# A change to a kernel

A Trainium2 kernel in Tile. Each change is traced through the code before it is run; then its result is given, and at the end why.

## The inputs

From the reference program:

~~~python
D_MODEL = 1024
BATCH = 1
SEQ = 1024
DEPTH = 2
GRID_W = 64
CTX_LEN = 256
EPS = 1e-6
F_GROUPS = 4
F_GROUP_DIM = D_MODEL // 16
F_WIDTH = F_GROUPS * F_GROUP_DIM
M_HEADS = 4
M_HEAD_DIM = 3 * D_MODEL // 32
M_WIDTH = M_HEADS * M_HEAD_DIM
M_CHUNK = 64
K_CONV = 5
A_HEADS = 4
A_NOPE = 64
A_ROPE = 32
A_V = 3 * D_MODEL // 32
A_WIDTH = A_HEADS * A_V
Q_LORA = D_MODEL // 4
KV_LORA = D_MODEL // 8
Q_BLOCK = 128
ROPE_THETA = 10000.0
MLP_HIDDEN = 4 * D_MODEL
IN_WIDTHS = (F_WIDTH, M_WIDTH, M_WIDTH, M_WIDTH, M_WIDTH, 4 * M_HEADS, Q_LORA, KV_LORA, A_ROPE)
IN_WIDTH = F_WIDTH + 4 * M_WIDTH + 4 * M_HEADS + Q_LORA + KV_LORA + A_ROPE
MIX_WIDTH = F_WIDTH + M_WIDTH + A_WIDTH
kernel_name = "hybrid_fourier_mlstm_mla_dit_block"
_drawn_inputs = setup_inputs
def setup_inputs(seed: int = 0) -> dict:
    key = jax.random.key(seed)
    ks = jax.random.split(key, 24)
    nrm = lambda k, shape, s: jax.random.normal(k, shape, jnp.float32) * s
    gain = lambda k, shape: 1.0 + 0.02 * jax.random.normal(k, shape, jnp.float32)
    f_bias = jnp.linspace(3.0, 6.0, M_HEADS, dtype=jnp.float32)
    z = jnp.zeros((M_HEADS,), jnp.float32)
    gate_base = jnp.concatenate([z, f_bias, z, f_bias])
    return {
        "x": nrm(ks[0], (BATCH, SEQ, D_MODEL), 1.0),
        "c": nrm(ks[1], (BATCH, D_MODEL), 1.0),
        "ctx": nrm(ks[2], (BATCH, CTX_LEN, D_MODEL), 1.0),
        "c_ctx": nrm(ks[3], (D_MODEL,), 1.0),
        "w_mod": nrm(ks[4], (DEPTH, D_MODEL, 6 * D_MODEL), 0.5 * D_MODEL ** -0.5),
        "b_mod": nrm(ks[5], (DEPTH, 6 * D_MODEL), 0.01),
        "g_norm1": gain(ks[6], (DEPTH, D_MODEL)),
        "g_norm2": gain(ks[7], (DEPTH, D_MODEL)),
        "w_in": nrm(ks[8], (DEPTH, D_MODEL, IN_WIDTH), D_MODEL ** -0.5),
        "b_gates": gate_base[None, :] + nrm(ks[9], (DEPTH, 4 * M_HEADS), 0.1),
        "conv_qk": nrm(ks[10], (DEPTH, K_CONV, 2 * M_WIDTH), K_CONV ** -0.5),
        "g_mlstm": gain(ks[11], (DEPTH, M_WIDTH)),
        "g_q_norm": gain(ks[12], (DEPTH, Q_LORA)),
        "g_kv_norm": gain(ks[13], (DEPTH, KV_LORA)),
        "w_uq": nrm(ks[14], (DEPTH, Q_LORA, A_HEADS * (A_NOPE + A_ROPE)), Q_LORA ** -0.5),
        "w_ukv": nrm(ks[15], (DEPTH, KV_LORA, A_HEADS * (A_NOPE + A_V)), KV_LORA ** -0.5),
        "w_out": nrm(ks[16], (DEPTH, MIX_WIDTH, D_MODEL), MIX_WIDTH ** -0.5),
        "w_up": nrm(ks[17], (DEPTH, D_MODEL, MLP_HIDDEN), D_MODEL ** -0.5),
        "w_down": nrm(ks[18], (DEPTH, MLP_HIDDEN, D_MODEL), MLP_HIDDEN ** -0.5),
        "g_final": gain(ks[19], (D_MODEL,)),
    }
def setup_inputs(seed=0):
    import zlib
    import numpy as np
    out = dict(_drawn_inputs(seed))
    spreads = {}
    factors = {'ctx': 3.681,
     'g_norm1': 8.0,
     'g_norm2': 4.488,
     'g_mlstm': 8.0,
     'g_q_norm': 8.0,
     'g_kv_norm': 8.0,
     'g_final': 2.858}
    for name, (base, spread) in spreads.items():
        noise = np.random.default_rng([zlib.crc32(name.encode()), seed]).standard_normal(out[name].shape)
        drawn = base * np.exp(spread * noise) if base else spread * noise
        out[name] = __import__('jax').numpy.asarray(drawn.astype(out[name].dtype))
    for name, factor in factors.items():
        out[name] = (out[name] * factor).astype(out[name].dtype)
    return out
~~~

## The kernel

This version passes the check below. Parts that the changes do not touch are left out, as marked.

~~~python
import concourse.bass as bass
import concourse.tile as tile
from concourse import mybir
F32 = mybir.dt.float32
F32R = mybir.dt.float32r
I32 = mybir.dt.int32
AF = mybir.ActivationFunctionType
ALU = mybir.AluOpType
AX = mybir.AxisListType
PSUM = bass.MemoryType.PSUM
D = 1024
NL = 1024
NCX = 256
NT = NL + NCX
EPS = 1e-6
HID = 4096
BLK = [(0, 512, 0), (512, 512, 0), (1024, 256, 1)]
V_C, V_BM, V_G1, V_G2, V_GF, V_CV, V_GM, V_GQ, V_GK, V_BG = 0, 16, 112, 128, 144, 152, 212, 218, 222, 224
NV = 226
# ... lines 20 to 22 left out
def build(tc, A, out, dbg=None):
    nc = tc.nc
    uid = [0]
    def nm(s):
        uid[0] += 1
        return f"{s}_{uid[0]}"
# ... lines 29 to 35 stand in the diff
        def __init__(self):
            self.l = []
        def __call__(self, name, bufs=1, side="left", space=None):
            kw = dict(name=nm(name), bufs=bufs, reuse_waits="tile")
            if space is not None:
                kw["space"] = space
            else:
                kw["side"] = side
            cm = tc.tile_pool(**kw)
            p = cm.__enter__()
            keep.append(p)
            self.l.append(cm)
            return p
        def close(self):
            for cm in reversed(self.l):
                cm.__exit__(None, None, None)
            self.l = []
    V, S, G, PE = nc.vector, nc.scalar, nc.gpsimd, nc.tensor
    def f32(ap):
        return ap.bitcast(F32)
    dram = Pools()
    dp = dram("dram", space=bass.MemoryType.DRAM)
    def DT(name, shape):
        return T(dp, shape, F32, tag=name)
    cpool = Pools()
    cst = cpool("const")
    ident = T(cst, [128, 128], tag="cst")
    nc.sync.dma_start(ident, A["cst"][:, :128])
    vec = T(cst, [128, NV], tag="vec")
# ... lines 65 to 67 left out
    modT = [T(cst, [128, 2, 48], tag=f"mod{l}") for l in range(2)]
    Gm = [[T(cst, [128, 2, 8], tag=f"G{l}{i}") for i in range(2)] for l in range(2)]
    gmh = T(cst, [128, 6], tag="gmh")
    V.tensor_scalar(gmh, vec[:, V_GM:V_GM + 6], 0.5, None, ALU.mult)
    cs = T(cst, [128, 8, 32], tag="cs")
    kcol = T(cst, [128, 4], tag="kcol")
    V.memset(kcol[:, 1:2], 2.282174203884313)
    def mm3(ps, lh, ll, rh, rl, first, last):
        PE.matmul(ps, lh, rh, start=first, stop=False)
        PE.matmul(ps, lh, rl, start=False, stop=False)
        PE.matmul(ps, ll, rh, start=False, stop=last)
# ... lines 79 to 89 stand in the diff
        V.tensor_scalar(hv, v, -0.5, None, ALU.mult)
        V.tensor_scalar(y.bitcast(I32), v.bitcast(I32), -0.5, 1597463007.0, ALU.mult, ALU.add)
        t = T(pool, [128, 16], tag="rs_t")[:rows, :n]
        for _ in range(3):
            V.tensor_tensor(t, y, y, ALU.mult)
            V.tensor_tensor(t, t, hv, ALU.mult)
            V.scalar_tensor_tensor(y, t, 1.5, y, ALU.add, ALU.mult)
    def rstd_bcast(ss, n, width, pool, psp, tag):
# ... lines 98 to 106 left out
        pb = T(psp, [128, 512], tag=tag)
        for t in range(nt):
            sl = slice(t * 128, (t + 1) * 128)
# ... lines 110 to 112 left out
    xs = [DT(f"xs{b}", [128, 8, BLK[b][1]]) for b in range(3)]
    dq = DT("dq", [384, NT])
    dk = DT("dk", [384, NT])
    dv = DT("dv", [NT, 768])
    du = DT("du", [256, NT])
    dg_ = DT("dgt", [16, NT])
    dA = DT("dA", [104, 1])
    dB = DT("dB", [104, 1])
    dmb = DT("dmb", [80, 1])
    dnu = DT("dnu", [80, 1])
    ddc = DT("ddc", [1, 80])
    dM = DT("dM", [104, 128])
# ... lines 125 to 147 stand in the diff
            sc = modT[l][:, w, 8 + 24 * i:16 + 24 * i]
            V.scalar_tensor_tensor(Gm[l][i][:, w], sc, 1.0, vec[:, (V_G1, V_G2)[i] + 8 * l:(V_G1, V_G2)[i] + 8 * l + 8],
                                   ALU.add, ALU.mult)
    def accum_ss(ss, x, j, pool, n):
        if j == 0:
            S.activation(ss[:, :n], x, AF.Square)
        else:
            sq = T(pool, [128, 512], tag="sq")
            S.activation(sq[:, :n], x, AF.Square)
            G.tensor_tensor(ss[:, :n], ss[:, :n], sq[:, :n], ALU.add)
    def modulate(l, i, b, xt, ss, h, pool, psp, tag):
# ... lines 159 to 177 stand in the diff
    th = T(wk, [128, 16], tag="gth")
    S.activation(th, gt, AF.Tanh)
# ... lines 180 to 190 stand in the diff
                ps = T(psA, [128, 4, 128], tag="tr", bufs=4)
                for i in range(4):
                    k = g * 4 + i
                    PE.transpose(ps[:, i, :], xi[:, k * 128:(k + 1) * 128], ident)
                (S.copy if g else V.tensor_copy)(xT[b][:, g * 4:g * 4 + 4, t * 128:(t + 1) * 128], ps)
# ... lines 196 to 203 stand in the diff
    st.close()
    order = [[8, 9, 0, 1, 2, 3, 4, 5, 6, 7], [9, 8, 7, 6, 5, 4, 3, 2, 1, 0]]
    for l in range(2):
# ... lines 207 to 213 stand in the diff
        aT = T(prep, [128, 104], tag="aT")
        wkT = T(prep, [128, 104], tag="wkT")
# ... lines 216 to 249 stand in the diff
            t0, n, w = BLK[b]
            ps = fm(r0, 0, b)
            gst = T(wk, [16, 512], tag="gst")
# ... lines 253 to 259 stand in the diff
        V.memset(Ft, 0.0)
        for d in range(2):
            for ty, tl in ((0, It), (1, Ft)):
                nc.sync.dma_start(tl[64 * d:64 * d + 40], dg_[(2 * d + ty) * 4:(2 * d + ty) * 4 + 4, :].rearrange("h (c t) -> (h c) t", t=128))
        ab = T(gp, [104, 128], tag="ab")
        S.activation(ab, Ft, AF.Abs)
        S.activation(ab, ab, AF.Exp, scale=-1.0)
        lf = T(gp, [104, 128], tag="lf")
        V.tensor_scalar(lf, ab, 2.0, None, ALU.add)
        V.reciprocal(lf, lf)
        V.tensor_tensor(ab, ab, lf, ALU.mult)
# ... lines 271 to 313 left out
        for d in range(2):
            sl = slice(40 * d, 40 * d + 40)
            nc.sync.dma_start(dmb[sl].rearrange("(h c) o -> h (c o)", h=4), mb[:, d])
            nc.sync.dma_start(dnu[sl].rearrange("(h c) o -> h (c o)", h=4), nU[:, d])
            nc.sync.dma_start(ddc[0, sl].rearrange("(h c) -> h c", h=4), dc[:, d])
        mc = T(gp, [104, 2], tag="mc")
        V.memset(mc, 0.0)
        for d in range(2):
            nc.sync.dma_start(mc[64 * d:64 * d + 40, 0:1], dmb[40 * d:40 * d + 40])
            nc.sync.dma_start(mc[64 * d:64 * d + 40, 1:2], dnu[40 * d:40 * d + 40])
# ... lines 324 to 333 stand in the diff
        for src, dst in ((a_, aT), (wkr, wkT), (cm, flT)):
            ps = T(pst, [128, 512], tag="t")
            PE.transpose(ps[:, :104], src, ident[:104, :104])
            V.tensor_copy(dst, ps[:, :104])
        do_gemv()
        r = unit(1)
        for b in range(3):
            t0, n, w = BLK[b]
            sets = [((0, 1), vec[:, V_GQ + 2 * l:V_GQ + 2 * l + 2], 256), ((3,), vec[:, V_GK + l:V_GK + l + 1], 128)]
            if w == 1 and not ctx_all:
                sets = sets[1:]
            for tiles, g, width in sets:
                s2 = T(wk, [128, 512], tag="s2", bufs=2)
                raw = []
                for j, i in enumerate(tiles):
                    ps = fm(r if i < 2 else r0, i % 2, b)
                    o = T(wk, [128, 512], tag="ev", bufs=2)
                    S.copy(o[:, :n], ps[:, :n])
                    raw.append(o)
                    accum_ss(s2, o[:, :n], j, wk, n)
                R = rstd_bcast(s2, n, width, wk, pst, "t")
                for j, o in enumerate(raw):
                    V.scalar_tensor_tensor(o[:, :n], o[:, :n], g[:, j:j + 1], R[:, :n], ALU.mult, ALU.mult)
                    if width == 256:
# ... lines 358 to 372 stand in the diff
        for ti in range(6):
            if ti % 2 == 0:
                r = unit(3 + ti // 2)
            dst = (dq, dk)[ti // 3]
            cx = ctx_all or ti >= 3
            W = 1286 if cx else 1028
            i = ti % 3
            if True:
                rb = T(wk, [128, 1286], tag="rb")
                G.memset(rb[:, 0:2], 0.0)
                G.memset(rb[:, 1026:1028], 0.0)
                if cx:
                    G.memset(rb[:, 1284:1286], 0.0)
                for b in range(3 if cx else 2):
                    t0, n, w = BLK[b]
# ... lines 388 to 397 left out
                V.scalar_tensor_tensor(ac[:, :W4], rb[:, :W4], 1.0, ac[:, :W4], ALU.add, ALU.mult)
                rows = slice(i * 128, (i + 1) * 128)
# ... lines 400 to 402 left out
            do_gemv()
        for u in range(3):
            r = unit(6 + u)
            for b in range(3 if (ctx_all or u < 2) else 2):
                t0, n, w = BLK[b]
                for t in range(n // 128):
# ... lines 409 to 415 stand in the diff
                    if nv:
                        S.copy(o[:, :nv], ps[:, :nv])
                    if nv < 256:
# ... lines 419 to 430 stand in the diff
        nc.sync.dma_start(msk, A["cst"][:, C_MK:C_MK + 256].rearrange("p (d t) -> p d t", d=2))
        def fourier(atp):
            tb = [T(atp, [128, 2, 4, 512], F32R, tag="tb", bufs=2) for _ in range(2)]
            cc = T(atp, [128, 2, 128], tag="cc")
            nc.sync.dma_start(cc, A["cst"][:, C_CC:C_CC + 256].rearrange("p (d t) -> p d t", d=2))
            for i in range(2):
                for hl in range(2):
                    nc.gpsimd.dma_start(tb[i][:, hl], A["dft"][:, i, hl])
            ar = T(atp, [1, 512], F32R, tag="ar")
            nc.gpsimd.dma_start(ar, A["cst"][0:1, C_AR:C_AR + 512])
            acol = T(atp, [128, 2], F32R, tag="acol")
# ... lines 442 to 447 left out
            for (o, N, scl) in ((0, NL, 1.0), (NL, NCX, 2.0))[:2 if ctx_all else 1]:
# ... lines 449 to 459 left out
                for src, M in ((up, CC), (um, SS)):
# ... lines 461 to 466 left out
                    ucs.append(uc)
                uh = T(atp, [1, 2, 256], F32R, tag="uh")
                ps = T(psS, [128, 512], tag="s")
                for i in range(2):
                    PE.matmul(ps[0:1, i * 128:(i + 1) * 128], uT[:, i, o + H:o + H + 1], CC, start=True, stop=True)
                split((uh[:, 0], uh[:, 1]), ps[0:1, :256], lo=V)
                for i in range(2):
                    sl = slice(i * 128, (i + 1) * 128)
                    pa = T(psS, [128, 512], tag="s")
                    st_ = (slice(None) if N == NL else slice(0, 512, 4))
                    for j in range(nt):
# ... lines 478 to 484 stand in the diff
                    for j in range(nt):
                        for hl in range(2):
                            PE.matmul(pc[:, 0:2], ucs[0][:, hl, j, sl], acol, start=(j + hl == 0), stop=False)
                    for hl in range(2):
                        PE.matmul(pc[:, 0:2], uh[:, hl, sl], acol[0:1, :], start=False, stop=hl == 1)
                    bs = T(atp, [128, 512], tag="bs")
                    S.activation(bs[:, :H], pb[:, :H], AF.Copy, scale=scl)
                    V.scalar_tensor_tensor(yt[:, i, o:o + H], pa[:, :H], scl, bs[:, :H], ALU.mult, ALU.subtract)
                    V.scalar_tensor_tensor(yt[:, i, o + H + 1:o + N][:, ::-1], pa[:, 1:H], scl, bs[:, 1:H], ALU.mult, ALU.add)
                    S.activation(yt[:, i, o + H:o + H + 1], pc[:, 0:1], AF.Copy, scale=scl)
            nc.sync.dma_start(dy[0:256].rearrange("(i p) t -> p i t", p=128)[:, :, :nn], yt[:, :, :nn])
        def tok(ci):
            return slice(ci * 128, (ci + 1) * 128)
# ... lines 498 to 504 left out
        def mlstm():
# ... lines 506 to 508 left out
            for p in range(9):
                for d in range(2):
# ... lines 511 to 517 left out
                    kt = T(mlp_, [128, 384], tag="kt", bufs=2)
# ... lines 519 to 536 left out
            for ci in range(10 if ctx_all else 8):
# ... lines 538 to 550 left out
                for d in range(2):
# ... lines 552 to 569 left out
                    po = T(psL, [128, 512], tag="l")
# ... lines 571 to 595 left out
                pt = T(psL, [128, 512], tag="l")
                for i in range(3):
                    PE.transpose(pt[:, i * 128:(i + 1) * 128], mo[:, i * 128:(i + 1) * 128], ident)
                ym = T(mlp_, [128, 3, 128], tag="ym", bufs=2)
                for i in range(3):
                    S.activation(ym[:, i], pt[:, i * 128:(i + 1) * 128], AF.Copy, scale=gmh[:, 3 * l + i:3 * l + i + 1])
                nc.sync.dma_start(dy[256:640].rearrange("(i p) t -> p i t", p=128)[:, :, tok(ci)], ym)
                yield
        scale = 96.0 ** -0.5
        def attention(atp):
            rope = T(atp, [128, NL], tag="rope")
            nc.sync.dma_start(rope[64:128], A["cst"][64:128, C_RP:C_RP + NL])
# ... lines 608 to 617 stand in the diff
                kr = krw[64:96, tt]
                if w == 0:
                    kr = T(atp, [96, 512], tag="qf", bufs=1)[64:96, :n]
                    t1 = T(atp, [96, 512], tag="q1")
                    V.tensor_tensor(kr, krw[64:96, tt], rope[64:96, tt], ALU.mult)
                    V.tensor_tensor(t1[64:96, :n], krw[96:128, tt], rope[96:128, tt], ALU.mult)
                    V.tensor_tensor(kr, kr, t1[64:96, :n], ALU.add)
                for i in range(2):
# ... lines 626 to 637 stand in the diff
                    tt = slice(t0, t0 + n)
                    ps = T(psS, [128, 512], tag="s")
# ... lines 640 to 646 stand in the diff
                    ps = T(psS, [128, 512], tag="s")
                    for k in range(2):
                        cols = slice(512 * k + 128 * h, 512 * k + 128 * h + 128)
                        mm3(ps[:, :n], wq[:, 0, cols], wq[:, 1, cols], cqn[:, 0, k, tt], cqn[:, 1, k, tt], k == 0, k == 1)
                    qf = T(atp, [96, 512], tag="qf", bufs=1)
                    if w == 0:
                        S.copy(qf[:64, :n], ps[:64, :n])
                        q1 = T(atp, [96, 512], tag="q1")
                        V.tensor_tensor(qf[64:96, :n], ps[64:96, :n], rope[64:96, tt], ALU.mult)
                        V.tensor_tensor(q1[64:96, :n], ps[96:128, :n], rope[96:128, tt], ALU.mult)
# ... lines 657 to 709 stand in the diff
        gens = [attention(mx("at")), mlstm()]
        ga, gm_ = gens
        alive = True
        while alive:
            alive = False
            for g, k in ((ga, 2), (gm_, 1)):
                for _ in range(k):
                    try:
                        next(g)
                        alive = True
                    except StopIteration:
                        pass
# ... lines 722 to 763 stand in the diff
        pst = mp("pst", bufs=2, space=PSUM)
        NG = HID // 256
        ss = [T(xp, [128, BLK[b][1]], tag=f"ss{b}") for b in range(3)]
        def up_block(wu, b):
            n = BLK[b][1]
            res = []
            for g in range(2):
                ps = T(psu, [128, 512], tag="u")
                for k in range(8):
                    mm3(ps[:, :n], wu[g][:, 0, k], wu[g][:, 1, k], h2[b][:, 0, k], h2[b][:, 1, k], k == 0, k == 7)
# ... lines 774 to 780 left out
        def down_block(wd, b, a, g):
            t0, n, w = BLK[b]
            for j in range(8):
                ps = T(psd, [128, 512], tag="d")
                sl = slice(j * 128, (j + 1) * 128)
                for i in range(2):
                    mm3(ps[:, :n], wd[i][:, 0, sl], wd[i][:, 1, sl], a[i][:, 0, :n], a[i][:, 1, :n], i == 0, i == 1)
                V.scalar_tensor_tensor(xT[b][:, j], ps[:, :n], modT[l][:, w, 40 + j:41 + j], xT[b][:, j], ALU.mult, ALU.add)
                if g == NG - 1:
# ... lines 790 to 809 stand in the diff
                    down_block(*pend)
                pend = (wd, b, a, g)
        down_block(*pend)
        if not last:
            hT = [T(bigp, [128, 2, 8, BLK[b][1]], F32R, tag=f"A{b}") for b in range(3)]
            for b in range(3):
                nc.sync.dma_start(xs[b], xT[b])
                modulate(l + 1, 0, b, xT[b], ss[b], hT[b], wk, pst, "t")
            mp.close()
# ... lines 819 to 829 stand in the diff
                    ot = T(wk, [128, 1024], tag="ot", bufs=2)
                    for g in range(2):
                        ps = T(psd, [128, 512], tag="d")
                        for i in range(4):
                            PE.transpose(ps[:, i * 128:(i + 1) * 128], xn[:, g * 4 + i, t * 128:(t + 1) * 128], ident)
                        (S.copy if g else V.tensor_copy)(ot[:, g * 512:(g + 1) * 512], ps)
# ... lines 836 to 842 stand in the diff
    import numpy as np
    g = {k: np.asarray(v) for k, v in inputs.items()}
    f = np.float32
    A = {"xl": np.ascontiguousarray(g["x"][0]), "xc": np.ascontiguousarray(g["ctx"][0]), "w_mod": np.ascontiguousarray(g["w_mod"])}
    kr = np.arange(2192, 2224)
    partner = lambda i: i.reshape(2, 2, 8)[:, ::-1].reshape(-1)
    R = lambda a, b: np.arange(a, b)
    cols = [np.concatenate([R(1792, 1808), np.resize(R(1792, 1808), 48), kr, partner(kr), R(2064, 2192)]), R(1808, 2064)]
    cols += [R(a, a + 256) for a in (0, 256, 512, 768, 1024, 1280, 1536)]
    w = g["w_in"].reshape(2, 8, 128, -1).transpose(0, 2, 1, 3)
# ... lines 853 to 901 left out
    hi = ((t.view(np.uint32) + np.uint32(0x800)) & np.uint32(0xFFFFF000)).view(f)
    t = np.stack([hi, t - hi], 1)
    A["dft"] = np.ascontiguousarray(t.reshape(2, 2, 4, 128, 512).transpose(3, 0, 1, 2, 4))
    return A
def make(A, dbg=None):
    import concourse.bacc as _bacc
    nc = _bacc.Bacc("TRN2", target_bir_lowering=False, num_devices=1)
    aps = {}
# ... lines 910 to 916 stand in the diff
    from concourse.bass_utils import run_bass_kernel_spmd
    A = host_arrays(inputs)
    nc = make(A)
    r = run_bass_kernel_spmd(nc, [{f"in_{k}": v for k, v in A.items()}], core_ids=[0])
    return r.results[0]["out_0"].reshape(1, 1024, 1024)
~~~

## The check

Each version is built for the chip and then run in the instruction-level simulator with its race detector on. The run must end, and the outputs must be finite and agree with the reference within bounds. A version can fail by a data race, a semaphore race, a deadlock, NaN or inf, wrong values, a read of memory that it has not written, or a refusal by the build. The simulator fills memory that was never written with NaN and refuses most reads of bytes that still belong to an earlier tile. Tile gives a tile its slot at its first write; tiles of one tag take their slots in the order in which the code first writes them, while other ready work may be reordered; a deadlock over slots is found when the kernel is built. The race detector takes semaphore waits and drains, with what follows from them, as order. Queue order serves between TensorE's matmuls and transposes, except in the row-tile case below; on another engine it does not order a compute instruction's write after an earlier compute instruction's read, whatever the distance. It also counts as data races, when nothing orders them, two engines on one PSUM bank and 32-partition quadrant, reads included; two matmuls from different row tiles of one tiling mode into one bank and quadrant; and two Pool instructions in which different Q7 cores both read or both write the same 16 partitions, the cores being counted from each operand's start partition. A wait on an engine's compute instruction covers its earlier compute instructions. Most reads of SBUF or PSUM bytes last written under another tensor's name are refused, padding included.

## Change 1, to the kernel above

~~~diff
--- before.py
+++ after.py
@@ -29,7 +29,8 @@
     seen, alias = {}, {}
     def T(pool, shape, dt=F32, tag=None, **kw):
         tag = alias.get(tag, tag)
-        kw = seen.setdefault((id(pool), tag), kw)
+        assert kw == seen.setdefault((id(pool), tag), kw) or not kw, tag
+        kw = seen[(id(pool), tag)]
         return pool.tile(list(shape), dt, tag=tag, name=nm(tag), **kw)
     keep = []
     class Pools:
@@ -79,11 +80,15 @@
     def split(dst, src, hi=None, lo=None):
         (hi or S).activation(dst[0], src, AF.Copy) if (hi is None or hi is S) else hi.tensor_copy(dst[0], src)
         (lo or G).tensor_tensor(dst[1], src, f32(dst[0]), ALU.subtract)
-    def wload(pool, src, n, tag, lo=None):
-        f = T(pool, [128, n], tag=tag + "f")
-        nc.sync.dma_start(f, src)
-        r = T(pool, [128, 2, n], F32R, tag=tag + "r")
-        split((r[:, 0], r[:, 1]), f, lo=lo)
+    ring = None
+    def wunit(src):
+        f = T(ring, [128, 1024], tag="wf", bufs=2)
+        if len(src.shape) == 3:
+            nc.sync.dma_start(f.rearrange("p (k m) -> p k m", k=src.shape[1]), src)
+        else:
+            nc.sync.dma_start(f, src)
+        r = T(ring, [128, 2, 1024], F32R, tag="wr", bufs=6)
+        split((r[:, 0], r[:, 1]), f)
         return r
     def rstd_small(y, v, n, pool, rows=128):
         hv = T(pool, [128, 16], tag="rs_h")[:rows, :n]
@@ -125,23 +130,25 @@
     dW = DT("dW", [104, 128])
     dy = DT("dy", [1024, NT])
     dC = DT("dC", [2, 10, 96, 388])
+    dsm = DT("dsm", [4, 3, 512])
+    drc = DT("drc", [4, 3, 512])
     def gemv_round(l, r, pool, psp, tags):
         ps = T(psp, [128, 512], tag=tags[0])
         for k in range(8):
-            w = T(pool, [128, 1024], tag="gvw")
-            nc.sync.dma_start(w, A["w_mod"][l, k * 128:(k + 1) * 128, r * 1024:(r + 1) * 1024])
+            w = T(ring, [128, 2048], tag="wr", bufs=6)
+            nc.sync.dma_start(w, A["w_mod"][l, k * 128:(k + 1) * 128, r * 2048:(r + 1) * 2048])
             for j in range(4):
-                PE.matmul(ps[32 * j:32 * j + 32, :256], cs[:, k, :], w[:, j * 256:(j + 1) * 256], start=k == 0, stop=k == 7)
-        sb = T(pool, [128, 256], tag="gvs", bufs=1)
-        V.tensor_copy(sb, ps[:, :256])
+                PE.matmul(ps[32 * j:32 * j + 32, :], cs[:, k, :], w[:, j * 512:(j + 1) * 512], start=k == 0, stop=k == 7)
+        sb = T(pool, [128, 512], tag="gvs")
+        V.tensor_copy(sb, ps)
         p2 = T(psp, [128, 4, 128], tag=tags[1])
-        for i in range(2):
+        for i in range(4):
             PE.transpose(p2[:, i, :], sb[:, i * 128:(i + 1) * 128], ident)
         for w in range(2):
             V.tensor_tensor(
-                modT[l][:, w, r * 8:(r + 1) * 8].rearrange("p (j i) -> p j i", j=4),
-                p2[:, 0:2, w::32].rearrange("p i j -> p j i"),
-                vec[:, V_BM + 48 * l + 8 * r:V_BM + 48 * l + 8 * r + 8].rearrange("p (j i) -> p j i", j=4),
+                modT[l][:, w, r * 16:(r + 1) * 16].rearrange("p (j i) -> p j i", j=4),
+                p2[:, :, w::32].rearrange("p i j -> p j i"),
+                vec[:, V_BM + 48 * l + 16 * r:V_BM + 48 * l + 16 * r + 16].rearrange("p (j i) -> p j i", j=4),
                 ALU.add)
     def make_G(l, i):
         for w in range(2):
@@ -159,19 +166,24 @@
         n, w = BLK[b][1], BLK[b][2]
         R = rstd_bcast(ss, n, D, pool, psp, tag)
         for k in range(8):
-            t = T(pool, [128, 512], tag="md_t")
-            V.scalar_tensor_tensor(t[:, :n], xt[:, k, :], Gm[l][i][:, w, k:k + 1], R[:, :n], ALU.mult, ALU.mult)
+            t = T(pool, [128, 512], tag="md_t")[:, :n]
+            V.scalar_tensor_tensor(t, xt[:, k, :], Gm[l][i][:, w, k:k + 1], R[:, :n], ALU.mult, ALU.mult)
             sh = modT[l][:, w, 24 * i + k:24 * i + k + 1]
-            S.activation(h[:, 0, k, :], t[:, :n], AF.Identity, bias=sh)
-            V.scalar_tensor_tensor(h[:, 1, k, :], t[:, :n], sh, f32(h[:, 0, k, :]), ALU.add, ALU.subtract)
-    big = Pools()
-    bigp = big("big")
+            if k % 3 == 0:
+                S.activation(h[:, 0, k, :], t, AF.Identity, bias=sh)
+                V.scalar_tensor_tensor(h[:, 1, k, :], t, sh, f32(h[:, 0, k, :]), ALU.add, ALU.subtract)
+            else:
+                S.activation(t, t, AF.Identity, bias=sh)
+                split((h[:, 0, k, :], h[:, 1, k, :]), t)
+    rg = Pools()
+    ring = rg("ring", side="right")
+    bigp = rg("big", side="right")
     hT = [T(bigp, [128, 2, 8, BLK[b][1]], F32R, tag=f"A{b}") for b in range(3)]
     st = Pools()
-    xp = st("xp", side="right")
+    xp = st("xp")
     xT = [T(xp, [128, 8, BLK[b][1]], tag=f"x{b}") for b in range(3)]
     ss = [T(xp, [128, BLK[b][1]], tag=f"ss{b}") for b in range(3)]
-    wk = st("startup", bufs=2, side="right")
+    wk = st("startup", bufs=1)
     psA = st("psA", bufs=2, space=PSUM)
     gt = T(wk, [128, 16], tag="gt")
     V.tensor_scalar(gt, vec[:, V_C:V_C + 16], 0.5, None, ALU.mult)
@@ -180,11 +192,10 @@
     V.memset(cs, 0.0)
     for w in range(2):
         V.scalar_tensor_tensor(cs[:, :, w], th[:, 8 * w:8 * w + 8], 1.0, gt[:, 8 * w:8 * w + 8], ALU.add, ALU.mult)
-    gvp = st("gvp", bufs=8, side="right")
     for b in range(3):
         t0, n, _ = BLK[b]
         for t in range(n // 128):
-            xi = T(wk, [128, 1024], tag="xin", bufs=4)
+            xi = T(wk, [128, 1024], tag="xin", bufs=3)
             src = A["xl"][t0 + t * 128:t0 + t * 128 + 128, :] if b < 2 else A["xc"][t * 128:t * 128 + 128, :]
             nc.sync.dma_start(xi, src)
             for g in range(2):
@@ -196,8 +207,7 @@
         nc.sync.dma_start(xs[b], xT[b])
         for k in range(8):
             accum_ss(ss[b], xT[b][:, k, :], k, wk, n)
-    gemv_round(0, 0, gvp, psA, ("gv", "tr"))
-    gemv_round(0, 1, gvp, psA, ("gv", "tr"))
+    gemv_round(0, 0, wk, psA, ("gv", "tr"))
     make_G(0, 0)
     for b in range(3):
         modulate(0, 0, b, xT[b], ss[b], hT[b], wk, psA, "gv")
@@ -207,7 +217,7 @@
         last = l == 1
         ctx_all = not last
         ap_ = Pools()
-        prep = ap_("prep", side="right")
+        prep = ap_("prep")
         cqn = T(prep, [128, 2, 2, NT], F32R, tag="cqn")
         ckn = T(prep, [128, 2, NT], F32R, tag="ckn")
         krw = T(prep, [128, NT], tag="krw")
@@ -216,34 +226,29 @@
         flT = T(prep, [128, 104], tag="flT")
         decb = T(prep, [96, 80], tag="decb")
         ip = Pools()
-        wp = ip("w", side="right")
-        wk = ip("wk", side="right")
-        gvp = ip("gvp", bufs=2, side="right") if l == 0 else None
+        wk = ip("wk")
         psm = ip("psm", bufs=4, space=PSUM)
         pst = ip("pst", bufs=2, space=PSUM)
-        gv = [(0, 2), (0, 3), (0, 4), (0, 5)] + [(1, i) for i in range(6)] if l == 0 else []
+        psg = ip("psg", bufs=1, space=PSUM)
+        alias["rb_d"] = "sq"
+        gv = [(0, 1), (0, 2), (1, 0), (1, 1), (1, 2)] if l == 0 else []
         def unit(u):
-            r = T(wp, [128, 2, 8, 256], F32R, tag="wr", bufs=2)
-            for q in range(4):
-                f = T(wp, [128, 2, 256], tag="wf", bufs=3)
-                s_ = slice(2 * q, 2 * q + 2)
-                nc.sync.dma_start(f, A["w_in"][l, u, :, s_, :])
-                split((r[:, 0, s_], r[:, 1, s_]), f)
-            return r
+            return [wunit(A["w_in"][l, u, :, 4 * q:4 * q + 4, :]).rearrange("p l (k m) -> p l k m", k=4) for q in range(2)]
         def fm(r, i, b):
             n = BLK[b][1]
             ps = T(psm, [128, 512], tag="mm")
+            sl = slice(i * 128, (i + 1) * 128)
             for k in range(8):
-                sl = slice(i * 128, (i + 1) * 128)
-                mm3(ps[:, :n], r[:, 0, k, sl], r[:, 1, k, sl], hT[b][:, 0, k, :], hT[b][:, 1, k, :], k == 0, k == 7)
+                w_ = r[k // 4]
+                mm3(ps[:, :n], w_[:, 0, k % 4, sl], w_[:, 1, k % 4, sl], hT[b][:, 0, k, :], hT[b][:, 1, k, :], k == 0, k == 7)
             return ps
         def do_gemv():
             if gv:
                 a = gv.pop(0)
-                gemv_round(*a, gvp, pst, ("t", "t"))
-                if a[1] == 1:
+                gemv_round(*a, wk, psg, ("gv", "gv"))
+                if a[1] == 0:
                     make_G(a[0], 0)
-                if a[1] == 4:
+                if a[1] == 2:
                     make_G(a[0], 1)
         r0 = unit(0)
         for b in range(3):
@@ -253,7 +258,7 @@
             S.activation(gst[:, :n], ps[:16, :n], AF.Identity, bias=vec[:16, V_BG + l:V_BG + l + 1])
             nc.sync.dma_start(dg_[:, t0:t0 + n], gst[:, :n])
             S.copy(krw[64:128, t0:t0 + n], ps[64:128, :n])
-        gp = ip("gp", side="right")
+        gp = ip("gp")
         It = T(gp, [104, 128], tag="It")
         Ft = T(gp, [104, 128], tag="Ft")
         V.memset(It, 0.0)
@@ -324,10 +329,10 @@
         nc.sync.dma_start(decb, ddc.partition_broadcast(96) if False else ddc.to_broadcast([96, 80]))
         V.tensor_scalar(cm, cm, mc[:, 0:1], None, ALU.max)
         nc.sync.dma_start(dM, cm)
-        wi = T(gp, [104, 128], tag="wi")
+        wi = T(gp, [104, 128], tag="It")
         S.activation(wi, cm, AF.Exp, bias=mc[:, 0:1], scale=-1.0)
         nc.sync.dma_start(dW, wi)
-        wkr = T(gp, [104, 128], tag="wkr")
+        wkr = T(gp, [104, 128], tag="lf")
         S.activation(wkr, a_, AF.Exp, bias=mc[:, 1:2])
         V.tensor_tensor(cm, cm, bt, ALU.add)
         S.activation(cm, cm, AF.Exp, bias=kcol[:104, 1:2], scale=-1.0)
@@ -358,15 +363,6 @@
                         split((cqn[:, 0, j, t0:t0 + n], cqn[:, 1, j, t0:t0 + n]), o[:, :n], lo=V)
                     else:
                         split((ckn[:, 0, t0:t0 + n], ckn[:, 1, t0:t0 + n]), o[:, :n], lo=V)
-        do_gemv()
-        r = unit(2)
-        for i in range(2):
-            for b in range(3 if ctx_all else 2):
-                t0, n, w = BLK[b]
-                ps = fm(r, i, b)
-                o = T(wk, [128, 512], tag="ev", bufs=2)
-                S.copy(o[:, :n], ps[:, :n])
-                nc.sync.dma_start(du[i * 128:(i + 1) * 128, t0:t0 + n], o[:, :n])
         do_gemv()
         cvh = T(wk, [128, 30], tag="cvh")
         V.tensor_copy(cvh, vec[:, V_CV + 30 * l:V_CV + 30 * l + 30])
@@ -409,7 +405,7 @@
                     ps = T(psm, [128, 512], tag="mm")
                     for k in range(8):
                         sl = slice(t * 128, (t + 1) * 128)
-                        mm3(ps[:, :256], hT[b][:, 0, k, sl], hT[b][:, 1, k, sl], r[:, 0, k, :], r[:, 1, k, :], k == 0, k == 7)
+                        mm3(ps[:, :256], hT[b][:, 0, k, sl], hT[b][:, 1, k, sl], r[k // 4][:, 0, k % 4, :], r[k // 4][:, 1, k % 4, :], k == 0, k == 7)
                     rows = slice(t0 + t * 128, t0 + (t + 1) * 128)
                     nv = (256, 128, 0)[u]
                     o = T(wk, [128, 256], tag="vo", bufs=2)
@@ -419,12 +415,22 @@
                         S.activation(o[:, nv:], ps[:, nv:256], AF.Tanh, scale=0.5)
                     nc.sync.dma_start(dv[rows, u * 256:(u + 1) * 256], o)
             do_gemv()
+        r = unit(2)
+        for i in range(2):
+            for b in range(3 if ctx_all else 2):
+                t0, n, w = BLK[b]
+                ps = fm(r, i, b)
+                o = T(wk, [128, 512], tag="ev", bufs=2)
+                S.copy(o[:, :n], ps[:, :n])
+                nc.sync.dma_start(du[i * 128:(i + 1) * 128, t0:t0 + n], o[:, :n])
         ip.close()
-        big.close()
+        alias.clear()
+        rg.close()
         mx = Pools()
         mlp_ = mx("ml")
-        psS = mx("psS", bufs=3, space=PSUM)
-        psT = mx("psT", bufs=2, space=PSUM)
+        psS = mx("psS", bufs=2, space=PSUM)
+        psM = mx("psM", bufs=2, space=PSUM)
+        psT = mx("psT", bufs=1, space=PSUM)
         psV = mx("psV", bufs=1, space=PSUM)
         psL = mx("psL", bufs=2, space=PSUM)
         msk = T(mlp_, [128, 2, 128], tag="msk")
@@ -478,7 +484,7 @@
                         mm3(pa[:, :H], ucs[0][:, 0, j, sl], ucs[0][:, 1, j, sl], tb[0][:, 0, j, st_], tb[0][:, 1, j, st_], j == 0, False)
                     PE.matmul(pa[:, :H], uh[:, 0, sl], ar[:, :H], start=False, stop=False)
                     PE.matmul(pa[:, :H], uh[:, 1, sl], ar[:, :H], start=False, stop=True)
-                    pb = T(psS, [128, 512], tag="s")
+                    pb = T(psM, [128, 512], tag="m")
                     for j in range(nt):
                         mm3(pb[:, :H], ucs[1][:, 0, j, sl], ucs[1][:, 1, j, sl], tb[1][:, 0, j, st_], tb[1][:, 1, j, st_], j == 0, j == nt - 1)
                     pc = T(psT, [128, 512], tag="t")
@@ -608,10 +614,13 @@
             wq = T(atp, [128, 2, 1024], F32R, tag="wq")
             wkv = T(atp, [128, 2, 640], F32R, tag="wkv")
             for w_, src, n in ((wq, A["w_uq"][l], 1024), (wkv, A["w_ukv"][l], 640)):
-                f = T(atp, [128, NT], tag="P", bufs=2)
+                f = T(atp, [128, 1024], tag="wfa", bufs=1)
                 nc.sync.dma_start(f[:, :n], src)
                 split((w_[:, 0], w_[:, 1]), f[:, :n])
-            KT = [T(atp, [96, 2, NT], F32R, tag=f"KT{i}") for i in range(2)]
+            KT = [T(atp, [97, 2, NT], F32R, tag=f"KT{i}") for i in range(2)]
+            for i in range(2):
+                V.memset(f32(KT[i][96:97, 0]), -1.0)
+                V.memset(f32(KT[i][96:97, 1]), 0.0)
             for b in range(3):
                 t0, n, w = BLK[b]
                 tt = slice(t0, t0 + n)
@@ -626,12 +635,14 @@
                     split((KT[i][64:96, 0, tt], KT[i][64:96, 1, tt]), kr, lo=V)
             for h in range(4):
                 if h % 2 == 0:
-                    Vt = T(atp, [128, 2, 10, 192], F32R, tag="Vt")
+                    Vt = T(atp, [128, 2, 10, 2, 97], F32R, tag="Vt")
+                    V.memset(f32(Vt[:, 0, :, :, 96:97]), 1.0)
+                    V.memset(f32(Vt[:, 1, :, :, 96:97]), 0.0)
                     for t in range(10):
                         ps = T(psS, [128, 512], tag="s")
                         cols = slice(256 + 96 * h, 256 + 96 * h + 192)
                         mm3(ps[:, :192], ckn[:, 0, tok(t)], ckn[:, 1, tok(t)], wkv[:, 0, cols], wkv[:, 1, cols], True, True)
-                        split((Vt[:, 0, t], Vt[:, 1, t]), ps[:, :192], lo=V)
+                        split((Vt[:, 0, t, :, 0:96], Vt[:, 1, t, :, 0:96]), ps[:, :192].rearrange("p (h e) -> p h e", h=2), lo=V)
                 K = KT[h % 2]
                 for b in range(3):
                     t0, n, w = BLK[b]
@@ -640,7 +651,7 @@
                     cols = slice(64 * h, 64 * h + 64)
                     mm3(ps[:64, :n], wkv[:, 0, cols], wkv[:, 1, cols], ckn[:, 0, tt], ckn[:, 1, tt], True, True)
                     split((K[0:64, 0, tt], K[0:64, 1, tt]), ps[:64, :n], lo=V)
-                Q = T(atp, [96, 2, NT], F32R, tag="Q", bufs=1)
+                Q = T(atp, [97, 2, NT], F32R, tag="Q", bufs=1)
                 for b in range(3 if ctx_all else 2):
                     t0, n, w = BLK[b]
                     tt = slice(t0, t0 + n)
@@ -657,53 +668,48 @@
                         V.tensor_tensor(qf[64:96, :n], qf[64:96, :n], q1[64:96, :n], ALU.add)
                     else:
                         S.copy(qf[:, :n], ps[:96, :n])
-                    split((Q[:, 0, tt], Q[:, 1, tt]), qf[:, :n], lo=G)
+                    split((Q[:96, 0, tt], Q[:96, 1, tt]), qf[:, :n], lo=G)
                 yield
-                for qb in range(5 if ctx_all else 4):
-                    kts = list(range(10)) if qb < 4 else [8, 9]
-                    kbs = [0, 1, 2] if qb < 4 else [2]
-                    PT = [T(atp, [128, 2, 5, 256], F32R, tag="PT", bufs=3) for _ in range(2 if qb < 4 else 1)]
-                    for qs in range(2):
-                        qt = slice(qb * 256 + qs * 128, qb * 256 + qs * 128 + 128)
-                        mx3 = T(atp, [128, 8], tag="mx3", bufs=2)
-                        pss = []
+                for qb in range(3 if ctx_all else 2):
+                    q0, nq, w = BLK[qb]
+                    tt = slice(q0, q0 + nq)
+                    kts = list(range(10)) if w == 0 else [8, 9]
+                    kbs = [0, 1, 2] if w == 0 else [2]
+                    mx4 = T(atp, [128, 4, 4], tag="mx4", bufs=2)
+                    m1 = T(atp, [128, 4], tag="m1", bufs=2)
+                    nqt = nq // 128
+                    pr = T(psT, [128, 512], tag="t")
+                    for qs in range(nqt):
                         for i, b in enumerate(kbs):
                             t0, n, _ = BLK[b]
-                            ps = T(psS, [128, 512], tag="s")
-                            mm3(ps[:, :n], Q[:, 0, qt], Q[:, 1, qt], K[:, 0, t0:t0 + n], K[:, 1, t0:t0 + n], True, True)
-                            V.tensor_reduce(mx3[:, i:i + 1], ps[:, :n], AX.X, ALU.max)
-                            pss.append(ps)
-                        nb = len(kbs)
-                        V.tensor_reduce(mx3[:, 3:4], mx3[:, :nb], AX.X, ALU.max)
-                        V.tensor_scalar(mx3[:, 3:4], mx3[:, 3:4], -scale, None, ALU.mult)
-                        Pm = T(atp, [128, NT], tag="P", bufs=2)
-                        for i, b in enumerate(kbs):
-                            t0, n, _ = BLK[b]
-                            S.activation(Pm[:, t0:t0 + n], pss[i][:, :n], AF.Exp, bias=mx3[:, 3:4], scale=scale, accum_out=mx3[:, 4 + i:5 + i])
-                        if nb > 1:
-                            V.tensor_reduce(mx3[:, 7:8], mx3[:, 4:4 + nb], AX.X, ALU.add)
-                            V.reciprocal(mx3[:, 7:8], mx3[:, 7:8])
-                        else:
-                            V.reciprocal(mx3[:, 7:8], mx3[:, 4:5])
-                        k0 = kts[0] * 128
-                        V.tensor_scalar(Pm[:, k0:], Pm[:, k0:], mx3[:, 7:8], None, ALU.mult)
-                        for gk in (((0, 1, 2, 3), (4,), (5, 6, 7, 8), (9,)) if nb > 1 else ((8, 9),)):
-                            pt = T(psT, [128, 4, 128], tag="t")
-                            for i, kt in enumerate(gk):
-                                PE.transpose(pt[:, i, :], Pm[:, kt * 128:(kt + 1) * 128], ident)
-                            pp, o_ = (PT[gk[0] // 5], gk[0] % 5) if nb > 1 else (PT[0], gk[0] - 8)
-                            ks = slice(o_, o_ + len(gk))
-                            qs_ = slice(qs * 128, qs * 128 + 128)
-                            split((pp[:, 0, ks, qs_], pp[:, 1, ks, qs_]), pt[:, :len(gk), :], lo=V)
-                        yield
+                            ps = T(psM, [128, 512], tag="m")
+                            PE.matmul(ps[:, :n], Q[:96, 0, q0 + qs * 128:q0 + qs * 128 + 128], K[:96, 0, t0:t0 + n], start=True, stop=True)
+                            V.tensor_reduce(mx4[:, qs, i:i + 1], ps[:, :n], AX.X, ALU.max)
+                        V.tensor_reduce(m1[:, qs:qs + 1], mx4[:, qs, :len(kbs)], AX.X, ALU.max)
+                        PE.transpose(pr[0:1, qs * 128:(qs + 1) * 128], m1[:, qs:qs + 1], ident)
+                    split((Q[96:97, 0, tt], Q[96:97, 1, tt]), pr[0:1, :nq], lo=V)
                     po = T(psV, [128, 512], tag="v")
-                    vs = slice((h % 2) * 96, (h % 2) * 96 + 96)
                     for kt in kts:
-                        pp, o_ = (PT[kt // 5], kt % 5) if nb > 1 else (PT[0], kt - 8)
-                        mm3(po[:96, :256], Vt[:, 0, kt, vs], Vt[:, 1, kt, vs], pp[:, 0, o_, :], pp[:, 1, o_, :], kt == kts[0], kt == kts[-1])
-                    ya = T(atp, [96, 256], tag="ya", bufs=2)
-                    S.copy(ya, po[:96, :256])
-                    nc.sync.dma_start(dy[640 + 96 * h:736 + 96 * h, qb * 256:qb * 256 + 256], ya)
+                        ps = T(psS, [128, 512], tag="s")
+                        mm3(ps[:, :nq], K[:, 0, tok(kt)], K[:, 1, tok(kt)], Q[:, 0, tt], Q[:, 1, tt], True, True)
+                        pf = T(atp, [128, 512], tag="P", bufs=3)
+                        S.activation(pf[:, :nq], ps[:, :nq], AF.Exp, scale=scale)
+                        PT = T(atp, [128, 2, 512], F32R, tag="PT", bufs=5)
+                        split((PT[:, 0, :nq], PT[:, 1, :nq]), pf[:, :nq], hi=V)
+                        mm3(po[:97, :nq], Vt[:, 0, kt, h % 2], Vt[:, 1, kt, h % 2], PT[:, 0, :nq], PT[:, 1, :nq], kt == kts[0], kt == kts[-1])
+                        if kt % 2:
+                            yield
+                    ya = T(atp, [97, 512], tag="ya", bufs=2)
+                    S.copy(ya[:, :nq], po[:97, :nq])
+                    nc.sync.dma_start(dsm[h, qb:qb + 1, :nq], ya[96:97, :nq])
+                    rc = T(atp, [128, 4], tag="rc", bufs=2)
+                    nc.sync.dma_start(rc[:, :nqt], dsm[h, qb, :nq].rearrange("(c p) -> p c", p=128))
+                    V.reciprocal(rc[:, :nqt], rc[:, :nqt])
+                    nc.sync.dma_start(drc[h, qb, :nq].rearrange("(c p) -> p c", p=128), rc[:, :nqt])
+                    Rb = T(atp, [96, 512], tag="Rb", bufs=2)
+                    nc.sync.dma_start(Rb[:, :nq], drc[h, qb:qb + 1, :nq].to_broadcast([96, nq]))
+                    G.tensor_tensor(ya[:96, :nq], ya[:96, :nq], Rb[:, :nq], ALU.mult)
+                    nc.sync.dma_start(dy[640 + 96 * h:736 + 96 * h, tt], ya[:96, :nq])
         fp = Pools()
         fourier(fp("fo"))
         fp.close()
@@ -722,42 +728,50 @@
         mx.close()
         ap_.close()
         nb = 3 if ctx_all else 2
-        big = Pools()
-        bigp = big("big")
+        rg = Pools()
+        ring = rg("ring", side="right")
+        bigp = rg("big", side="right")
         yT = [T(bigp, [128, 2, 8, BLK[b][1]], F32R, tag=f"A{b}") for b in range(nb)]
         xpp = Pools()
-        xp = xpp("xp", side="right")
+        xp = xpp("xp")
         xT = [T(xp, [128, 8, BLK[b][1]], tag=f"x{b}") for b in range(3)]
         ss = [T(xp, [128, BLK[b][1]], tag=f"ss{b}") for b in range(3)]
         op = Pools()
-        wp = op("w", bufs=2, side="right")
-        wk = op("wk", bufs=2, side="right")
+        wk = op("wk", bufs=2)
         psm = op("psm", bufs=6, space=PSUM)
         pst = op("pst", bufs=2, space=PSUM)
+        wo = [wunit(A["w_out"][l, j]).rearrange("p l (k m) -> p l k m", k=8) for j in range(1)]
         for k in range(8):
             for b in range(nb):
                 t0, n, w = BLK[b]
-                yf = T(wk, [128, 512], tag="yf", bufs=4)
+                yf = T(wk, [128, 512], tag="yf", bufs=2)
                 nc.sync.dma_start(yf[:, :n], dy[k * 128:(k + 1) * 128, t0:t0 + n])
                 split((yT[b][:, 0, k], yT[b][:, 1, k]), yf[:, :n], lo=V)
+        def out_tile(j, b):
+            t0, n, w = BLK[b]
+            r = wo[j]
+            xo = T(wk, [128, 512], tag="xo", bufs=2)
+            nc.sync.dma_start(xo[:, :n], xs[b][:, j])
+            ps = T(psm, [128, 512], tag="mm")
+            for k in range(8):
+                mm3(ps[:, :n], r[:, 0, k], r[:, 1, k], yT[b][:, 0, k], yT[b][:, 1, k], k == 0, k == 7)
+            V.scalar_tensor_tensor(xT[b][:, j], ps[:, :n], modT[l][:, w, 16 + j:17 + j], xo[:, :n], ALU.mult, ALU.add)
+            accum_ss(ss[b], xT[b][:, j], j, wk, n)
         for j in range(8):
-            r = wload(wp, A["w_out"][l, j], 1024, "wo").rearrange("p l (k m) -> p l k m", k=8)
-            for b in range(nb):
-                t0, n, w = BLK[b]
-                xo = T(wk, [128, 512], tag="xo", bufs=4)
-                nc.sync.dma_start(xo[:, :n], xs[b][:, j])
-                ps = T(psm, [128, 512], tag="mm")
-                for k in range(8):
-                    mm3(ps[:, :n], r[:, 0, k], r[:, 1, k], yT[b][:, 0, k], yT[b][:, 1, k], k == 0, k == 7)
-                V.scalar_tensor_tensor(xT[b][:, j], ps[:, :n], modT[l][:, w, 16 + j:17 + j], xo[:, :n], ALU.mult, ALU.add)
-                accum_ss(ss[b], xT[b][:, j], j, wk, n)
+            if j:
+                wo.append(wunit(A["w_out"][l, j]).rearrange("p l (k m) -> p l k m", k=8))
+            if j < 4:
+                for b in range(nb):
+                    out_tile(j, b)
+        for b in range(nb):
+            for j in range(4, 8):
+                out_tile(j, b)
         h2 = [T(bigp, [128, 2, 8, BLK[b][1]], F32R, tag=f"A{b}") for b in range(nb)]
         for b in range(nb):
             modulate(l, 1, b, xT[b], ss[b], h2[b], wk, pst, "t")
         op.close()
         mp = Pools()
-        wp = mp("w", side="right")
-        wk = mp("wk", side="right")
+        wk = mp("wk")
         alias["sq"] = alias["rb_d"] = alias["md_t"] = "rr"
         psu = mp("psu", bufs=3, space=PSUM)
         psd = mp("psd", bufs=3, space=PSUM)
@@ -790,20 +804,8 @@
                     accum_ss(ss[b], xT[b][:, j], j, wk, n)
         pend = None
         for g in range(NG):
-            wu = [wload(wp, A["w_up"][l, 2 * g + i], 1024, "wu").rearrange("p l (k m) -> p l k m", k=8) for i in range(2)] if False else None
-            wu, wd = [], []
-            for i in range(2):
-                f = wp.tile([128, 1024], F32, tag="wf", name=nm("wf"), bufs=2)
-                nc.sync.dma_start(f, A["w_up"][l, 2 * g + i])
-                r = wp.tile([128, 2, 1024], F32R, tag="wu", name=nm("wu"), bufs=3)
-                split((r[:, 0], r[:, 1]), f)
-                wu.append(r.rearrange("p l (k m) -> p l k m", k=8))
-            for i in range(2):
-                f = wp.tile([128, 1024], F32, tag="wf", name=nm("wf"), bufs=2)
-                nc.sync.dma_start(f, A["w_dn"][l, 2 * g + i])
-                r = wp.tile([128, 2, 1024], F32R, tag="wd", name=nm("wd"), bufs=2 if nb == 3 else 4)
-                split((r[:, 0], r[:, 1]), f)
-                wd.append(r)
+            wu = [wunit(A["w_up"][l, 2 * g + i]).rearrange("p l (k m) -> p l k m", k=8) for i in range(2)]
+            wd = [wunit(A["w_dn"][l, 2 * g + i]) for i in range(2)]
             for b in range(nb):
                 a = up_block(wu, b)
                 if pend is not None:
@@ -819,11 +821,11 @@
             alias.clear()
             xpp.close()
         else:
-            fo = [T(bigp, [128, 2, 8, BLK[b][1]], F32R, tag=f"A{b}") for b in range(2)]
+            fo = [T(bigp, [128, 2, 8, BLK[b][1]], F32, tag=f"A{b}") for b in range(2)]
             for b in range(2):
                 t0, n, _ = BLK[b]
                 R = rstd_bcast(ss[b], n, D, wk, pst, "t")
-                xn = f32(fo[b][:, 0])
+                xn = fo[b][:, 0]
                 for k in range(8):
                     V.scalar_tensor_tensor(fo[b][:, 0, k], xT[b][:, k], vec[:, V_GF + k:V_GF + k + 1], R[:, :n], ALU.mult, ALU.mult)
                 for t in range(n // 128):
@@ -836,7 +838,7 @@
                     nc.sync.dma_start(out[t0 + t * 128:t0 + (t + 1) * 128, :], ot)
             mp.close()
             xpp.close()
-            big.close()
+            rg.close()
     cpool.close()
     dram.close()
 def host_arrays(inputs):
@@ -910,7 +912,7 @@
     for name, a in A.items():
         aps[name] = nc.dram_tensor(f"in_{name}", a.shape, mybir.dt.from_np(a.dtype), kind="ExternalInput").ap()
     o = nc.dram_tensor("out_0", (1024, 1024), F32, kind="ExternalOutput").ap()
-    with tile.TileContext(nc) as tc:
+    with tile.TileContext(nc, schedule_with_timeline_sim=True) as tc:
         build(tc, aps, o, dbg)
     return nc
 def kernel(**inputs):
~~~

### Trace

1. Hunks in order.
 - `T` asserts that a tag's keywords agree.
 - `wload` becomes `wunit` on pool `ring` (wf bufs 2, wr bufs 6).
 - `dsm` and `drc` are new DRAM tiles.
 - `gemv_round` takes 2048 columns per round through tag `wr`.
 - `modulate` splits two of three k through S and G.
 - Pools move sides: `ring` and `big` right, the rest left; startup bufs fall.
 - `unit` returns two 4-k halves, `psg` is added, `rb_d` is aliased to `sq`, and the `gv` list has 5 rounds.
 - `wi` takes tag `It`, `wkr` takes tag `lf`.
 - Unit 2 moves to the end of the projections.
 - PSUM pools become psS 2, psM 2, psT 1, psV 1, psL 2.
 - Attention is rewritten with transposed scores, a 97th row and `dsm`/`drc`.
 - The output projection and MLP use `wunit`; `fo` is F32; the scheduler gets a flag.

2. Name `ring`. It is None at first, then `ring = rg("ring", side="right")` in `build`, the scope of the closures. First use is the startup `gemv_round`, after that line. After `rg.close()` nothing uses it until the second `ring = rg(...)` ahead of `wo = [wunit(...)]`. For l = 1 the pool opened inside l = 0 is still open, because `rg.close()` runs only in the next mixing part. Closed.

3. Keywords: `wr` always has bufs=6, `wf` 2, `qf` 1, `P` only 3, `ev` 2; `tr` is first seen with bufs=4 and gemv passes none. `keep` stops pool ids from being reused. The `rb_d` call is in left-out lines.

4. Gemv indices. r = 0..2 covers 3 x 2048 = 6144 columns. Chunk (r, j, i) is column r*2048 + j*512 + i*128, so modT index 16r + 4j + i, which the rearranges give. Round 0 makes chunks 0..15 (shift, scale 1), then `make_G(l,0)`; round 2 makes 32..47, then `make_G(l,1)`. Both conditions `a[1] == 0` and `a[1] == 2` match. Five rounds remain and do_gemv is called once before unit(1), once before `cvh`, then six times in `ti`: enough.

5. Gemv PSUM: four matmuls write quadrants 32j with 512 fp32, one bank each, different column tiles and one row tile. The PSUM page says `first_mm` clears only the quadrants written, so j = 1 leaves j = 0 intact. `psg` has one slot and two tiles: ps is last read by `V.tensor_copy(sb, ps)`, before p2's first write. No cycle. Banks: 4 + 2 + 1 = 7; startup 2 + 4 = 6.

6. Ring slots during projection. r0 holds two, since `fm(r if i < 2 else r0, ...)` still needs it after unit(1). The first do_gemv runs eight tiles through the other four, each freed by its matmuls; unit(1) then takes two. Total live 4 of 6. MLP: at g+1 live are wd(g), wu(g+1), wd(g+1) = 6; wu(g) was finished in the previous trip, and wd(g) is freed by `down_block(*pend)`, which needs only wu(g+1) before it. Exactly enough.

7. Output projection: `wo` gathers 8 units on 6 slots. j = 0..3 run their tiles at once, so unit 6 waits for unit 0 and unit 7 for unit 1, both already consumed in code order. Units 4..7 are live together: 4. Each b sees j = 0..7 in order, so `ss` is initialised at j == 0. Closed.

8. Tags `It` and `lf`. Is either read after `wi` or `wkr` is first written? The visible later reads include `cm`, `a_`, `bt`. The lines binding `a_` and `bt` are left out; nothing printed makes them views of `It` or `lf`.

9. Space, op phase: ring 8192 + 49152, big 81920, xp 46080, const about 3552, and wk with bufs 2: yf, xo, sq, md_t 4096 each, rb_d at most about 4096. Sum 57344 + 81920 + 46080 + 3552 + 20480 = 209376 bytes, against 224 - 16 = about 208 KiB. Small rstd tiles add hundreds. It fits on what is printed, with about 3 KiB left; the left-out const tiles are uncertain. Startup is about 2 KB less. Projection: 139264 + 3552 + prep 37408 + wk about 27000 leaves near 5 KiB for `gp`, whose reuse of tags suits that.

10. Attention rows. KT row 96 is memset -1 (hi) and 0 (lo); rows 0:64 and 64:96 are split in. Q row 96 for `tt` comes from `split((Q[96:97, 0, tt], ...), pr[0:1, :nq], lo=V)`, before `Q[:, 0, tt]` is read; the max matmul uses only `Q[:96]`. The product is s - max. Dropping the lo parts from the max shifts it slightly, but numerator and denominator shift alike. Vt column 96 is 1 and 0, so po row 96 is the sum of P. Every byte read has a writer. `mx4[:, qs, :len(kbs)]` reads 3 or 1 written columns.

11. Legality: V reads pr in PSUM at partition 0 and Q in SBUF at 96. The Vector page's restriction concerns two SBUF inputs, so this pair is allowed. S reads pr before V, joined by the data Q hi. G works on f, wq, wkv, pf, PT, qf, Q, ya, Rb, all SBUF from partition 0; every PSUM split has lo=V. Could the fp32 bitcast memset on an F32R tile be refused, or 97 stationary columns? The Trainium skill does not say; -1, 1 and 0 are exact in any rounding, and the moving count stays 512 or 256, with 97 under 128.

12. PSUM in mixing: 2 + 2 + 1 + 1 + 2 = 8 banks. Now `po` on psV is held across yields; the printed mlstm lines use only psL (`po`, `pt`); the rest is left out. No yield falls between pr's first write and its split. Fourier holds pa in psS and pb in psM, pc in psT: no cycle. PT 5 and pf 3 slots free as po's matmuls go on.

13. DRAM path: ya row 96 to `dsm[h, qb]`, read as (c p) -> p c, reciprocal, to `drc`, broadcast to Rb. Element p + 128c returns to its place. Tile orders these through the same DRAM tiles; l = 1 rewrites are tracked likewise. Four-byte runs are slow, yet few: 512.

14. Modulate: S rewrites t in place, S writes h hi, G reads t and h hi; Tile sets the waits. Moving unit 2 keeps `du` written before `fourier`. `fo` F32 has the same bytes as before.

15. Weighing: no certain fault. Most doubtful are the SBUF margin, the left-out `a_`/`bt` bindings and the F32R memset. The riskiest new access is Q row 96, closed by the split from `pr` before the score matmul. The forecast is a pass.

Verdict before the run: it passes the check (chance of passing: 68 in 100).

### Result

The version passed the check.

## Why change 1 passed

A near version deadlocked:

~~~text
DeadlockException: Deadlock detected!
Tile wr_171_623 (needed by I-624, InstActivation from kernel.py::80) is waiting for a slot of tag 'wr' of pool 'ring_34' (bufs=1); all of that tag's slots are held by wr_169_618.
Tile wf_212_875 (needed by I-876, InstDMACopy from kernel.py::86) is waiting for a slot of tag 'wf' of pool 'ring_34' (bufs=2); all of that tag's slots are held by wf_170_621, wf_210_870.
Tile rb_315_1569 (needed by I-1570, InstMemset from kernel.py::375) is waiting for a slot of tag 'rb' of pool 'wk_165' (bufs=1); all of that tag's slots are held by rb_299_1417.
[cut]
~~~

From that version to this one (the hunks that bear on the fault; 5 others are left out):

~~~diff
--- before.py
+++ after.py
@@ -30,5 +30,6 @@
     def T(pool, shape, dt=F32, tag=None, **kw):
         tag = alias.get(tag, tag)
-        kw = seen.setdefault((id(pool), tag), kw)
+        assert kw == seen.setdefault((id(pool), tag), kw) or not kw, tag
+        kw = seen[(id(pool), tag)]
         return pool.tile(list(shape), dt, tag=tag, name=nm(tag), **kw)
     keep = []
@@ -135,9 +136,9 @@
         ps = T(psp, [128, 512], tag=tags[0])
         for k in range(8):
-            w = T(ring, [128, 2048], tag="wr")
+            w = T(ring, [128, 2048], tag="wr", bufs=6)
             nc.sync.dma_start(w, A["w_mod"][l, k * 128:(k + 1) * 128, r * 2048:(r + 1) * 2048])
             for j in range(4):
                 PE.matmul(ps[32 * j:32 * j + 32, :], cs[:, k, :], w[:, j * 512:(j + 1) * 512], start=k == 0, stop=k == 7)
-        sb = T(pool, [128, 512], tag="ev")
+        sb = T(pool, [128, 512], tag="gvs")
         V.tensor_copy(sb, ps)
         p2 = T(psp, [128, 4, 128], tag=tags[1])
~~~

The fragile place is the slot count of tag `wr`. `T` keeps the keywords of the first call for a pool and tag, and the first `wr` call on `ring` is in the startup `gemv_round`, not in `wunit`. Here that line reads `tag="wr", bufs=6`, and the new `assert kw == seen.setdefault(...) or not kw` refuses a later disagreement.

In the near version `gemv_round` passed no `bufs`, so `seen` stored an empty dict and the later `bufs=6` of `wunit` was dropped. The message prints it: `'wr' of pool 'ring_34' (bufs=1)`. `unit(0)` needs two halves together. The first, wr_169_618, cannot be released because `fm(r if i < 2 else r0, ...)` reads `r0` again after the tiles of unit(1), which stand behind the second in tag order, and I-624 needs the one slot for the second.

The rule comes from the code (first keywords win) and the message (one slot). With six slots the projection keeps at most `r0` and one unit, four tiles, plus gemv tiles that free themselves, and the MLP holds at most six at once.

The same edit moves `sb` from `ev` to `gvs`. Under `ev` the first projection `gemv_round` would have fixed one slot, while `raw` holds two tiles; that second stall is not run.

On a chip. No chip run of this version is shown, and a pass in the simulator leaves that open.

The trace in hindsight. Steps 3 and 6 decided it: `bufs=6` at every `wr` call, four live tiles of six in the projection, six of six in the MLP.

Step 9 is false in "Startup is about 2 KB less": `xin` 12288, `sq`, `gvs`, `md_t` and `rb_d` at most 2048 each, `gt` and `th` 64 each give 20608 bytes against 20480 in the op phase, about 128 more before the small rstd tiles of either phase are counted. Even so about 3 KiB remains on the printed tiles.

Steps 8, 9 and 12 rested partly on left-out lines (`a_` and `bt`, const tiles, the rest of `mlstm`), and step 11 left the F32R memset open. The pass settles these for the checker: space fits, the memset builds, and no stale read arises.

To carry over. When a tile helper remembers the keywords of a tag's first call and a change shares that tag between callers, find which call runs first and check that its `bufs` covers the most tiles live at once.
